# A change to a kernel

A Trainium2 kernel in raw Bass. Each change is traced through the code before it is run; then its result is given, and at the end why.

## The inputs

From the reference program:

~~~python
D_MODEL = 2048
BATCH = 1
SEQ = 256
DEPTH = 1
CHUNK = 64
EPS = 1e-6
A_HEADS = 8
A_DK = 128
A_DV = 128
A_CONV = 4
A_QK = A_HEADS * A_DK
A_V = A_HEADS * A_DV
B_HEADS = 4
B_DK = 128
B_DV = 256
B_GATE_RANK = 16
B_GATE_NORM = 16.0
B_QK = B_HEADS * B_DK
B_V = B_HEADS * B_DV
N_GROUPS = 4
EXP_PER_GROUP = 8
N_EXPERTS = N_GROUPS * EXP_PER_GROUP
TOPK_IN_GROUP = 2
D_FF_EXPERT = 512
ROW_BLOCK = 128
IN_SPLITS = (A_QK, A_QK, A_V, A_V, A_HEADS, A_HEADS,
             B_QK, B_QK, B_V, B_V, B_GATE_RANK, D_MODEL, D_MODEL)
IN_COLS = 2 * A_QK + 2 * A_V + 2 * A_HEADS + 2 * B_QK + 2 * B_V + B_GATE_RANK + 2 * D_MODEL
kernel_name = "hybrid_gdn_gla_hiermoe_block"
_drawn_inputs = setup_inputs
def setup_inputs(seed: int = 0) -> dict:
    key = jax.random.key(seed)
    ks = jax.random.split(key, 24)
    L, D = DEPTH, D_MODEL
    nrm = jax.random.normal
    dt = jnp.exp(jax.random.uniform(ks[4], (L, A_HEADS)) * (jnp.log(0.1) - jnp.log(0.001)) + jnp.log(0.001))
    return {
        "x": nrm(ks[0], (BATCH, SEQ, D), jnp.float32),
        "norm_mix": 1.0 + 0.01 * nrm(ks[1], (L, D)),
        "w_in": nrm(ks[2], (L, D, IN_COLS)) * D ** -0.5,
        "conv_a": nrm(ks[3], (L, A_CONV, 2 * A_QK + A_V)) * A_CONV ** -0.5,
        "a_log": jnp.log(jax.random.uniform(ks[5], (L, A_HEADS), minval=1.0, maxval=16.0)),
        "dt_bias": dt + jnp.log(-jnp.expm1(-dt)),
        "a_norm": 1.0 + 0.01 * nrm(ks[6], (L, A_DV)),
        "w_gk2": nrm(ks[7], (L, B_GATE_RANK, B_QK)) * B_GATE_RANK ** -0.5,
        "b_gk": 0.1 * nrm(ks[8], (L, B_QK)),
        "b_norm": 1.0 + 0.01 * nrm(ks[9], (L, B_DV)),
        "w_oa": nrm(ks[10], (L, A_V, D)) * A_V ** -0.5,
        "w_ob": nrm(ks[11], (L, B_V, D)) * B_V ** -0.5,
        "w_out": nrm(ks[12], (L, D, D)) * D ** -0.5,
        "norm_ffn": 1.0 + 0.01 * nrm(ks[13], (L, D)),
        "w_rg": nrm(ks[14], (L, D, N_GROUPS)) * D ** -0.5,
        "b_rg": 0.01 * nrm(ks[15], (L, N_GROUPS)),
        "w_re": nrm(ks[16], (L, D, N_GROUPS, EXP_PER_GROUP)) * D ** -0.5,
        "b_re": 0.01 * nrm(ks[17], (L, N_GROUPS, EXP_PER_GROUP)),
        "w1": nrm(ks[18], (L, N_EXPERTS, D, D_FF_EXPERT)) * D ** -0.5,
        "w3": nrm(ks[19], (L, N_EXPERTS, D, D_FF_EXPERT)) * D ** -0.5,
        "w2": nrm(ks[20], (L, N_EXPERTS, D_FF_EXPERT, D)) * D_FF_EXPERT ** -0.5,
        "norm_final": 1.0 + 0.01 * nrm(ks[21], (D,)),
    }
def setup_inputs(seed=0):
    import zlib
    import numpy as np
    out = dict(_drawn_inputs(seed))
    spreads = {}
    factors = {'norm_mix': 3.005,
     'a_norm': 8.0,
     'b_norm': 4.419,
     'norm_ffn': 3.853,
     'b_rg': 64.0,
     'b_re': 39.336,
     'norm_final': 30.522}
    for name, (base, spread) in spreads.items():
        noise = np.random.default_rng([zlib.crc32(name.encode()), seed]).standard_normal(out[name].shape)
        drawn = base * np.exp(spread * noise) if base else spread * noise
        out[name] = __import__('jax').numpy.asarray(drawn.astype(out[name].dtype))
    for name, factor in factors.items():
        out[name] = (out[name] * factor).astype(out[name].dtype)
    return out
~~~

## The kernel

This version passes the check below. Parts that the changes do not touch are left out, as marked.

~~~python
from contextlib import ExitStack
import concourse.bass as bass
from concourse import mybir
F32 = mybir.dt.float32
F32R = mybir.dt.float32r
I32 = mybir.dt.int32
ALU = mybir.AluOpType
ACT = mybir.ActivationFunctionType
AX = mybir.AxisListType
P = 128
D = 2048
SEQ = 256
NM = SEQ // P
KT = D // P
CB = 512
NC = D // CB
HT = KT // 2
# ... lines 18 to 24 stand in the diff
B_HEADS, B_DK, B_DV, RANK = 4, 128, 256, 16
GATE_NORM = 16.0
GH = 4
NG = A_HEADS // GH
GU = GH * NM
QSCALE = float(A_D) ** -0.5
# ... lines 31 to 44 left out
NE = GROUPS * EPG
FF = 512
FT = FF // P
CAP = 64
PAIRS = NE // 2
# ... lines 50 to 52 left out
BLOCKS = ([("gla", i, C_BQ + CB * i) for i in range(6)]
          + [("gdn0", i, c) for i, c in enumerate((C_AQ, C_AK, C_AV, C_AZ))]
          + [("gdn1", i, c + CB) for i, c in enumerate((C_AQ, C_AK, C_AV))]
          + [("gateB", i, C_MB + CB * i) for i in range(PRE)]
          + [("gdn1", 3, C_AZ + CB)]
          + [("gateA", i, C_MA + CB * i) for i in range(NC)])
RING_A = 3
NSPLIT = 2
RING_M = 16
MS = CT * CB
# ... lines 63 to 68 stand in the diff
             + [f"{w}{b}" for b in LEVELS[1:-1] for w in ("Y", "dU", "dT")]
             + ["Y64", "dU64", "wT", "u0", "S", "v1", "oi", "o", "oaT"])
STEPS = GLA_STEPS + [f"{s}.{g}" for g in range(NG) for s in GDN_STEPS]
FIRST_BLOCKS = 2
SPAN_BLOCKS = [7, 4 + PRE, 1 + NC]
# ... lines 74 to 96 left out
def build(nc, x, norm_mix, w_in, conv_a, a_log, dt_bias, a_norm, w_gk2, b_gk, b_norm, w_oa, w_ob, w_out,
          norm_ffn, w_rg, b_rg, w_re, b_re, w1, w3, w2, norm_final, y):
    x_v = x[0].rearrange("(m p) d -> p m d", p=P)
    y_v = y[0].rearrange("(m p) d -> p m d", p=P)
    win_v = w_in[0].rearrange("(p k) n -> p k n", k=KT)
    wout_v = w_out[0].rearrange("(k p) n -> p k n", p=P)
    woa_v = w_oa[0].rearrange("(k p) n -> p k n", p=P)
    wob_v = w_ob[0].rearrange("(k p) n -> p k n", p=P)
# ... lines 105 to 111 stand in the diff
            if name not in semaphores:
                semaphores[name] = ctx.enter_context(nc.semaphore(name))
            return semaphores[name]
        FREE = 53200
        ARENA = nc.sbuf_base + (-nc.sbuf_base) % 32
        arena = ctx.enter_context(nc.sbuf_tensor("arena", [P, FREE], F32))
        rounds_i = ctx.enter_context(nc.sbuf_tensor("rounds_i", [P, 2], I32))
        def cut(at, size):
            return arena[:, at:at + size], at + size
        def split_tensor(name, at, size):
            t = nc.alloc_sbuf_tensor_at(name, [P, size], F32R, offset=ARENA + 4 * at)
            return t[:, :]
# ... lines 124 to 127 left out
        OAB = H1 + KT * SEQ
        oaT_f, at = cut(OAB, A_HEADS * SEQ)
        obT_f, at = cut(at, A_HEADS * SEQ)
# ... lines 131 to 135 left out
        ringA, at = cut(RA, RING_A * CHUNK)
# ... lines 137 to 145 left out
        ringM = [arena[:, a:a + MS] for a in slot_at]
        consts = at
        x1 = arena[:, OAB:OAB + NM * D].rearrange("p (m d) -> p m d", m=NM)
        at = consts
        ident, at = cut(at, P)
        upT, at = cut(at, P)
        ones, at = cut(at, P)
        iota, at = cut(at, CAP)
# ... lines 154 to 157 left out
        wsm, at = cut(at, KT * (GROUPS + NE))
        cw, at = cut(at, 3 * A_HEADS * TAPS)
        zs, at = cut(at, NM * NSM)
        nmix, at = cut(at, KT)
        nffn, at = cut(at, KT)
        anorm, at = cut(at, 1)
        bnorm, at = cut(at, 2)
        bgk, at = cut(at, B_HEADS)
        alog, at = cut(at, A_HEADS)
        dtb, at = cut(at, A_HEADS)
        half16 = NM * A_HEADS
        beta, at = cut(at, half16)
        gdec, at = cut(at, half16)
        xa, at = cut(at, half16)
        na, at = cut(at, half16)
        gcol, at = cut(at, half16)
        gdif, at = cut(at, half16)
        eg, at = cut(at, half16)
        ekd, at = cut(at, half16)
        bhalf, at = cut(at, half16)
        beg, at = cut(at, half16)
        ss1, at = cut(at, NM)
        rstd, at = cut(at, NM)
        rstdh, at = cut(at, NM)
        ssqk, at = cut(at, 16)
        rqk, at = cut(at, 16)
        rms, at = cut(at, 16)
        rmf, at = cut(at, 16)
        pw, at = cut(at, 16)
        ss2, at = cut(at, NM)
        rstd2, at = cut(at, NM)
        nfft, at = cut(at, KT)
        ssp, at = cut(at, NM * NC)
        brg, at = cut(at, GROUPS)
        bre, at = cut(at, NE)
# ... lines 193 to 196 left out
        at = RM
        Z1_AT = at
        Z1, at = cut(at, 6 * NM * CB)
# ... lines 200 to 221 left out
        def zsl(which, i):
# ... lines 223 to 226 left out
            base = {"gla": Z1, "gdn0": Z0, "gdn1": Z1}[which]
            return base[:, i * NM * CB:(i + 1) * NM * CB].rearrange("p (m n) -> p m n", m=NM)
        at = RM + EARLY_SLOTS * MS
        x1c = []
        for i in range(2):
            t, at = cut(at, CT * SEQ)
            x1c.append(t.rearrange("p (k t) -> p k t", k=CT))
        sqs, at = cut(at, CB)
        assert at <= RA, (at, RA)
        h2, _ = cut(H1, NM * D)
        h2 = h2.rearrange("p (m k c) -> p m k c", m=NM, k=KT)
        at = SPLIT0
        xeT = []
# ... lines 240 to 252 stand in the diff
        Mt, at = cut(at, NM * NE)
        assert at <= consts, (at, consts)
# ... lines 255 to 271 stand in the diff
        tb = arena[:, MRG:MRG + NM * CB].rearrange("p (m n) -> p m n", m=NM)
        tyb = arena[:, MRG + 1024:MRG + 2048].rearrange("p (m n) -> p m n", m=NM)
        psum = ctx.enter_context(nc.psum_tensor("psum", [P, 8 * CB], F32))
        def bank(i, n=CB):
            return psum[:, i * CB:i * CB + n]
        def pair(step):
            return psum[:, (4 + 2 * (STEPS.index(step) % 2)) * CB:(4 + 2 * (STEPS.index(step) % 2)) * CB + 2 * CB]
        def drained(step):
            base, _, g = step.partition(".")
            g = int(g or 0)
            if base[0] == "Y" and base != "Y1":
# ... lines 283 to 296 left out
        def wait(eng, what):
            eng.wait_ge(sem(what[0]), what[1])
# ... lines 299 to 313 left out
        class Splitter:
# ... lines 315 to 329 left out
            def before(self, step, most=CHUNKS):
                i = STEPS.index(step)
                end, last = chunks_before(i), chunks_before(i - 1) if i else 0
# ... lines 333 to 339 left out
        def _(sp):
            sp.dma_start(xs0[:, 0, :], x_v[:, 0, :]).then_inc(sem("x_in0"), 16)
            sp.dma_start(nmix, norm_mix[0].rearrange("(p k) -> p k", k=KT)).then_inc(sem("nmix_in"), 16)
            sp.dma_start(xs0[:, 1, :], x_v[:, 1, :]).then_inc(sem("x_in1"), 16)
            def load(x, src):
                if x >= RING_A:
                    sp.wait_ge(sem("w_lo"), x - RING_A + 1)
# ... lines 347 to 362 left out
            for c in range(NC):
                if c == 1:
                    wait(sp, ("o_lo", 2))
                    for m in range(NM):
                        sp.dma_start(x1[:, m, :], x_v[:, m, :]).then_inc(sem("x_back"), 16)
# ... lines 368 to 371 left out
            def load_pair(pair, n, u, lo, hi, first=False):
                for j in range(lo, hi):
                    part, e = divmod(j, 2)
                    v, q = ((w1_v, w3_v, w2_v)[part // 4], part % 4)
                    slot = (PER_PAIR * u + j) % RING_M
                    if not first:
                        sp.wait_ge(sem("slotM_free"), n * PER_PAIR + (PER_PAIR * u + j + 1))
                    sp.dma_start(ringM[slot], v[bass.ds(pair * 2 + e, 1), :, q * MS:(q + 1) * MS]
                                 .rearrange("a p n -> (a p) n")).then_inc(sem(f"slotM{slot // 2}"), 16)
            wait(sp, ("mT", NC))
            load_pair(0, 0, 0, 0, EARLY_SLOTS, first=True)
            wait(sp, ("w_lo", CHUNKS))
            load_pair(0, 0, 0, EARLY_SLOTS, EARLY_SLOTS + RING_A, first=True)
            wait(sp, ("chunk", CHUNKS))
            load_pair(0, 0, 0, EARLY_SLOTS + RING_A, RING_M - 1, first=True)
            wait(sp, ("ss2", 1))
            wait(sp, ("logits", NC))
            load_pair(0, 0, 0, RING_M - 1, RING_M, first=True)
            wait(sp, ("rounds_ready", 1))
# ... lines 391 to 419 stand in the diff
            def link(ins):
                links[0] += 1
                ins.then_inc(sem("pool_link"), 1)
                pool.wait_ge(sem("pool_link"), links[0])
            nc.gpsimd.memset(ident, 0.0)
            nc.gpsimd.memset(ones, 1.0)
            nc.gpsimd.memset(pw, -0.5)
            link(nc.gpsimd.memset(upT, 1.0))
            nc.gpsimd.affine_select(out=ident, in_=ident, compare_op=ALU.not_equal, fill=1.0, base=0,
                                    pattern=[[-1, P]], channel_multiplier=1).then_inc(sem("ident"), 1)
            link(nc.gpsimd.affine_select(out=upT, in_=upT, compare_op=ALU.is_ge, fill=0.0, base=0,
                                         pattern=[[1, P]], channel_multiplier=-1))
            def small(dst, src, name):
                pool.dma_start(dst, src, allow_slow_non_contiguous=True).then_inc(sem(name), 16)
# ... lines 434 to 446 left out
            def masks(upper):
# ... lines 448 to 450 left out
                for part in range(2):
                    for b in LEVELS:
                        mb = P // (2 * b)
                        if upper:
                            base, st = ((-1000, [[-2 * b, mb], [1000, 2], [0, b]]) if part == 0
                                        else (b - 1, [[2 * b, mb], [0, 2], [0, b]]))
                        else:
                            base, st = ((-b, [[-2 * b, mb], [-1000, 2], [0, b]]) if part == 0
# ... lines 459 to 474 left out
            nc.gpsimd.tensor_tensor(rmf[:, 0:8], rms[:, 0:8], pw[:, 0:8], ALU.pow).then_inc(sem("b_rf"), 1)
            wait(pool, ("attn", len(LEVELS)))
            masks(upper=False)
            for g in range(NG):
# ... lines 479 to 501 left out
                nc.gpsimd.tensor_tensor(rqk, ssqk, pw, ALU.pow).then_inc(sem("rqk"), 1)
# ... lines 503 to 536 left out
            wait(pool, ("ss2", 1))
            link(nc.gpsimd.tensor_scalar(ss2, ss2, 1.0 / D, EPS, ALU.mult, ALU.add))
            nc.gpsimd.tensor_tensor(rstd2, ss2, pw[:, 0:NM], ALU.pow).then_inc(sem("rstd2"), 1)
            wait(pool, ("rounds_ready", 1))
            rounds = pool.value_load(rounds_i[0:1, 0:1], min_val=1, max_val=SEQ // CAP)
# ... lines 542 to 544 left out
            with pool.Fori(0, rounds) as r:
                with pool.Fori(0, PAIRS) as p:
                    n = r * PAIRS + p
                    pool.wait_ge(sem("gath"), n * 4 + 4)
                    pool.wait_ge(sem("combT"), n + 1)
                    for m in range(NM):
                        i = nc.gpsimd.tensor_tensor(
                            s4[:, m], io, pos[:, bass.ds(m * NE + 2 * p, 2)].unsqueeze(2).to_broadcast([P, 2, CAP]),
                            ALU.subtract)
                    pool.drain()
                    nc.gpsimd.tensor_scalar(sel, sel, 0.0, None, ALU.is_equal).then_inc(sem("sel"), 1)
                    pool.wait_ge(sem("sel"), n + 1)
                    for m in range(NM):
                        i = nc.gpsimd.tensor_tensor(
                            g4[:, m], s4[:, m],
                            Wt[:, bass.ds(m * NE + 2 * p, 2)].unsqueeze(2).to_broadcast([P, 2, CAP]), ALU.mult)
                    i.then_inc(sem("selg"), 1)
# ... lines 562 to 578 stand in the diff
                act.wait_ge(sem(f"raw{x % RING_A}"), 16 * (x // RING_A + 1))
                if x >= NSPLIT:
                    act.wait_ge(sem("chunk"), x - NSPLIT + 1)
                nc.scalar.activation(w_hi[x % NSPLIT], ringA[:, x % RING_A, :], ACT.Copy).then_inc(sem("w_hi"), 1)
            def evac(b):
# ... lines 584 to 592 left out
                for m in range(NM):
                    if which in ("gateA", "gateB"):
                        j = nc.scalar.activation(dst[:, m, :], bank(2 * (b % 2) + m), ACT.Tanh,
                                                 scale=rstdh[:, m:m + 1])
                    else:
                        j = nc.scalar.activation(dst[:, m, :], bank(2 * (b % 2) + m), ACT.Copy,
                                                 scale=rstd[:, m:m + 1])
# ... lines 600 to 603 left out
            for m in range(NM):
                act.wait_ge(sem(f"x_in{m}"), 16)
                nc.scalar.activation(Z1[:, m * D:(m + 1) * D], xs0[:, m, :], ACT.Square,
                                     accum_out=ss1[:, m:m + 1]).then_inc(sem("ss1"), 1)
            sp_ = Splitter(high, evac)
            act.wait_ge(sem("nmix_in"), 16)
            for i in range(8):
                act.wait_ge(sem("xTp"), i + 1)
                for k in range(2):
                    j = nc.scalar.activation(hTh[:, 2 * i + k, :], bank(i)[:, k * SEQ:(k + 1) * SEQ], ACT.Copy,
                                             scale=nmix[:, 2 * i + k:2 * i + k + 1])
# ... lines 615 to 627 left out
            nc.scalar.activation(mh(beta), zs3[:, :, 0:A_HEADS], ACT.Tanh, scale=0.5).then_inc(sem("tbeta"), 1)
# ... lines 629 to 648 left out
            nc.scalar.activation(T_["bqT"], pair("bqT"), ACT.Copy, scale=QSCALE).then_inc(sem("bqT"), 1)
            for i, b in enumerate(LEVELS):
# ... lines 651 to 655 left out
                nc.scalar.activation(T_["bE"], T_["bE"], ACT.Exp, scale=1.0 / GATE_NORM).then_inc(sem("bE"), 1)
# ... lines 657 to 660 left out
            nc.scalar.activation(T_["bE"], T_["bE"], ACT.Exp, scale=1.0 / GATE_NORM).then_inc(sem("bE"), 1)
            result("kd")
            nc.scalar.activation(T_["kdtok"], pair("kd")[:, 0:512], ACT.Copy).then_inc(sem("kdtok"), 1)
            result("bS")
            nc.scalar.activation(T_["bS"], pair("bS"), ACT.Copy).then_inc(sem("bS"), 1)
            bg = Z1[:, 4 * 1024:6 * 1024]
            nc.scalar.activation(T_["bth"], bg, ACT.Tanh, scale=0.5).then_inc(sem("bth"), 1)
# ... lines 668 to 674 left out
            nc.scalar.activation(T_["bkT"], T_["bo"][:, 1024:2048], ACT.Square).then_inc(sem("b_sq"), 1)
            for g in range(NG):
# ... lines 677 to 683 left out
                for i, w in ((0, "zqT"), (2, "zvT")):
                    result(w + s)
                    nc.scalar.activation(zg[i][:, :, TAPS - 1:], pair(w + s).rearrange("p (h t) -> p h t", h=GH),
                                         ACT.Copy).then_inc(sem(w), 1)
# ... lines 688 to 690 left out
                for i in range(3):
                    for h in range(GH):
                        j = nc.scalar.activation(c[i].rearrange("p (h t) -> p h t", h=GH)[:, h, :],
                                                 zg[i][:, h, 0:SEQ], ACT.Copy,
                                                 scale=cwv[:, i, g * GH + h, 0:1])
                    j.then_inc(sem("tap0"), 1)
                for i in range(3):
                    sp_.before("ssq" + s, most=2 if i else 3)
                    act.wait_ge(sem("conv"), 3 * g + i + 1)
                    nc.scalar.activation(T_[f"zT{i}"][:, 0:1024], c[i], ACT.Tanh, scale=0.5).then_inc(sem("tconv"), 1)
                wait(act, ("Dn", g + 1))
                nc.scalar.activation(T_["Dm"], T_["Dm"], ACT.Exp, scale=-1.0).then_inc(sem("expD"), 1)
                wait(act, ("DTn", g + 1))
                nc.scalar.activation(T_["DT"], T_["DT"], ACT.Exp).then_inc(sem("expDT"), 1)
                for i in range(2):
                    act.wait_ge(sem("silu"), 3 * g + i + 1)
                    nc.scalar.activation(T_[f"zT{i}"][:, 0:1024], c[i], ACT.Square).then_inc(sem("sq"), 1)
                result("khT" + s)
                nc.scalar.activation(T_["zT1"][:, 0:1024], pair("khT" + s), ACT.Copy).then_inc(sem("khT"), 1)
                for i, b in enumerate(LEVELS[1:]):
                    result(f"Y{b}" + s)
                    nc.scalar.activation(T_["Y"], pair(f"Y{b}" + s), ACT.Copy).then_inc(sem("Y"), 1)
# ... lines 713 to 718 left out
                nc.scalar.activation(T_["T"][:, 0:512], pair("u0" + s)[:, 0:512], ACT.Copy).then_inc(sem("u0"), 1)
                result("S" + s)
                nc.scalar.activation(T_["aS"], pair("S" + s)[:, 0:512], ACT.Copy).then_inc(sem("a_S"), 1)
                result("v1" + s)
                nc.scalar.activation(T_["T"][:, 512:1024], pair("v1" + s)[:, 0:512], ACT.Copy).then_inc(sem("v1"), 1)
                nc.scalar.activation(T_["L1"], Zb[:, 3 * 1024:4 * 1024], ACT.Tanh, scale=0.5).then_inc(sem("tz"), 1)
                sp_.before("o" + s)
                wait(act, ("a_o", g + 1))
                nc.scalar.activation(T_["zT1"][:, 0:1024], T_["Y"], ACT.Square).then_inc(sem("a_sq"), 1)
# ... lines 728 to 730 left out
            for i, o in enumerate((oaT_f, obT_f)):
                nc.scalar.activation(o_hi[i], o, ACT.Copy).then_inc(sem("o_hi"), 1)
            def high_columns(j):
                c = MERGE[j][0]
                act.wait_ge(sem("mTp"), j + 1)
                nc.scalar.activation(hTh[:, CT * c:CT * (c + 1), :].rearrange("p k t -> p (k t)"),
                                     psum[:, 6 * CB:8 * CB], ACT.Copy, scale=0.5).then_inc(sem("mTh"), 1)
# ... lines 738 to 751 left out
            for c in range(NC):
                sp_.follow(min(CH_MERGE + BCH * (c + 1) + 1, CHUNKS))
                act.wait_ge(sem("x1"), 2 * (c + 1))
                for m in range(NM):
                    if c or m:
                        act.wait_ge(sem("sq2"), NM * c + m)
                    nc.scalar.activation(sqs, x1[:, m, c * CB:(c + 1) * CB], ACT.Square,
                                         accum_out=ssp[:, m * NC + c:m * NC + c + 1]).then_inc(sem("sq2"), 1)
                wait(act, ("x1Tp", c + 1))
                nc.scalar.activation(x1c[c % 2].rearrange("p k t -> p (k t)"), psum[:, 4 * CB:6 * CB], ACT.Copy)\
                    .then_inc(sem("x1T"), 1)
            wait(act, ("rstd2", 1))
            for m in range(NM):
                nc.scalar.activation(h2[:, m], x1[:, m, :].rearrange("p (c k) -> p k c", k=KT), ACT.Copy,
                                     scale=rstd2[:, m:m + 1]).then_inc(sem("h2"), 1)
            wait(act, ("r_d", 1))
            nc.scalar.activation(rt["ed"], rt["d"], ACT.Exp).then_inc(sem("r_exp"), 1)
            wait(act, ("r_dm", 1))
            nc.scalar.activation(rt["e2"], rt["dm"], ACT.Exp).then_inc(sem("r_exp"), 1)
            wait(act, ("rounds_ready", 1))
# ... lines 772 to 827 stand in the diff
            def link(ins):
                links[0] += 1
                ins.then_inc(sem("dve_link"), 1)
                dve.wait_ge(sem("dve_link"), links[0])
            tt = nc.vector.tensor_tensor
            ts = nc.vector.tensor_scalar
            stt = nc.vector.scalar_tensor_tensor
            def low(x):
                dve.wait_ge(sem("w_hi"), x + 1)
                tt(w_lo[x % NSPLIT], ringA[:, x % RING_A, :], w_hi[x % NSPLIT].bitcast(F32), ALU.subtract)\
# ... lines 838 to 856 left out
            stt(na, xa, -1.0, xa, ALU.mult, ALU.min).then_inc(sem("na"), 1)
# ... lines 858 to 867 left out
            tt(gdif, pair("gc")[:, half16:2 * half16], gcol, ALU.subtract).then_inc(sem("gcol"), 1)
# ... lines 869 to 873 left out
            tt(b4, pair("gkT").rearrange("p (h t) -> p h t", h=B_HEADS),
               bgk.unsqueeze(2).to_broadcast([P, B_HEADS, SEQ]), ALU.add).then_inc(sem("gkx"), 1)
            dve.wait_ge(sem("gkx"), 1)
            stt(T_["bE"], T_["bT"], -1.0, T_["bT"], ALU.mult, ALU.min).then_inc(sem("gkn"), 1)
# ... lines 878 to 893 left out
            def add_level(i):
# ... lines 895 to 899 left out
                tt(T_["attn"], T_["attn"], T_["btmp"], ALU.add).then_inc(sem("attn"), 1)
                dve.wait_ge(sem("attn"), i + 1)
            for i, b in enumerate(LEVELS):
# ... lines 903 to 911 left out
                tt(eup, bup, ref, ALU.subtract).then_inc(sem("bdist"), 1)
# ... lines 913 to 942 left out
            ts(rms[:, 0:8], rms[:, 0:8], 1.0 / B_DV, EPS, ALU.mult, ALU.add).then_inc(sem("b_ms"), 1)
# ... lines 944 to 952 left out
            for i in range(2):
                result(f"obT{i}")
                for hf in range(2):
                    src = pair(f"obT{i}").rearrange("p (h f t) -> p h f t", h=2, f=2)[:, :, hf, :]
# ... lines 957 to 959 left out
            for g in range(NG):
# ... lines 961 to 983 left out
                for w in range(3):
                    dve.wait_ge(sem("tap0"), 3 * g + w + 1)
                    c4 = c[w].rearrange("p (h t) -> p h t", h=GH)
                    for k in range(1, TAPS):
                        if k < 3:
                            sp_.before("ssq" + s, most=1)
                        for h in range(GH):
                            wk = cwv[:, w, g * GH + h, k:k + 1]
                            src = zg[w][:, h, k:k + SEQ]
# ... lines 993 to 1000 left out
                ts(ssqk, pair("ssq" + s)[:, 0:16], 4 * EPS, None, ALU.add).then_inc(sem("ssqk"), 1)
                wait(dve, ("rqk", g + 1))
                result("ktok" + s)
                tt(units(T_["zT0"][:, 0:1024]), units(pair("ktok" + s)),
                   rqk[:, 8:16].unsqueeze(2).to_broadcast([P, GU, P]), ALU.mult).then_inc(sem("ktok"), 1)
# ... lines 1006 to 1016 left out
                stt(units(T_["U"]), units(pair("Y1" + s)), -1.0, idb, ALU.mult, ALU.add).then_inc(sem("U"), 1)
                stt(units(T_["T"]), units(T_["gB"]), -1.0, idb, ALU.mult, ALU.add).then_inc(sem("T"), 1)
                for i, b in enumerate(LEVELS[1:]):
# ... lines 1020 to 1023 left out
                    tt(T_["U"], T_["U"], pair(f"dU{b}" + s), ALU.subtract).then_inc(sem("U"), 1)
                    if b != 64:
                        dve.wait_ge(sem("T"), 6 * g + i + 1)
                        tt(T_["T"], T_["T"], pair(f"dT{b}" + s), ALU.subtract).then_inc(sem("T"), 1)
                    sp_.rest()
                result("oi" + s)
                tt(units(T_["inter"], GH), units(pair("oi" + s)[:, 0:512], GH),
                   mh(eg)[:, 1, hs_g].unsqueeze(2).to_broadcast([P, GH, P]), ALU.mult).then_inc(sem("inter"), 1)
# ... lines 1032 to 1039 left out
                nc.vector.reduce_sum(rms[:, 0:8], units(T_["zT1"][:, 0:1024]), axis=AX.X).then_inc(sem("a_ms"), 1)
# ... lines 1041 to 1051 left out
            for i, o in enumerate((oaT_f, obT_f)):
                dve.wait_ge(sem("o_hi"), i + 1)
                tt(o_lo[i], o, o_hi[i].bitcast(F32), ALU.subtract).then_inc(sem("o_lo"), 1)
            def low_columns(j):
                c = MERGE[j][0]
                dve.wait_ge(sem("mTh"), j + 1)
                stt(hTl[:, CT * c:CT * (c + 1), :].rearrange("p k t -> p (k t)"), psum[:, 6 * CB:8 * CB], 0.5,
                    hTh[:, CT * c:CT * (c + 1), :].rearrange("p k t -> p (k t)").bitcast(F32), ALU.mult,
                    ALU.subtract).then_inc(sem("mT"), 1)
            for j, (c, a_at, b_at, end) in enumerate(MERGE):
# ... lines 1062 to 1070 left out
                dve.wait_ge(sem("chunk"), end)
# ... lines 1072 to 1081 left out
                tt(gateA[:, :, cs], gateA[:, :, cs], tyb, ALU.add).then_inc(sem("merged"), 1)
# ... lines 1083 to 1087 left out
            for c in range(NC):
# ... lines 1089 to 1091 left out
                for m in range(NM):
                    if c == 0 and m == 0:
                        dve.wait_ge(sem("x_back"), 16 * NM)
                    tt(x1[:, m, cs], bank(2 * (c % 2) + m), x1[:, m, cs], ALU.add).then_inc(sem("x1"), 1)
            dve.wait_ge(sem("sq2"), NM * NC)
            nc.vector.reduce_sum(ss2, ssp.rearrange("p (m c) -> p m c", m=NM), axis=AX.X).then_inc(sem("ss2"), 1)
            dve.wait_ge(sem("small_in"), SMALL)
            dve.wait_ge(sem("logits"), NC)
# ... lines 1100 to 1111 left out
            wait(dve, ("rstd2", 1))
# ... lines 1113 to 1117 left out
            tt(m_(rt["d"]), m_(rt["lg"]), spread(rt["gm"], GROUPS), ALU.subtract).then_inc(sem("r_d"), 1)
# ... lines 1119 to 1133 left out
            tt(rt["dm"], rt["m2"], rt["m1"], ALU.subtract).then_inc(sem("r_dm"), 1)
# ... lines 1135 to 1151 left out
            tt(mge(Wt), m_(rt["ws"]).unsqueeze(2).to_broadcast([P, NM, GROUPS, EPG]), fg4, ALU.mult)
# ... lines 1153 to 1155 left out
            link(ts(pos, pos, 1.0, None, ALU.subtract))
            link(nc.vector.reduce_max(rt["mx"], bank(2, NE), axis=AX.X))
            ts(rt["c1"], rt["mx"], float(CAP), None, ALU.is_gt)
            ts(rt["c2"], rt["mx"], float(2 * CAP), None, ALU.is_gt)
            link(ts(rt["c3"], rt["mx"], float(3 * CAP), 1.0, ALU.is_gt, ALU.add))
            link(tt(rt["c1"], rt["c1"], rt["c2"], ALU.add))
# ... lines 1162 to 1175 stand in the diff
                dve.wait_ge(sem("hs"), n + 1)
# ... lines 1177 to 1208 stand in the diff
            def done(step, ins):
                ins.then_inc(sem(full(step)[0]), 1)
            def open_pair(step):
                i = STEPS.index(step)
                if i >= 2:
                    wait(pe, drained(STEPS[i - 2]))
            def chunk(x, m_banks, lhs, k0, start, stop):
                pe.wait_ge(sem("w_lo"), x + 1)
                wh, wl = w_hi[x % NSPLIT], w_lo[x % NSPLIT]
                for m in range(NM):
                    for k in range(CT):
                        cs, ms = slice(k * CB, (k + 1) * CB), slice(m * P, (m + 1) * P)
# ... lines 1221 to 1233 left out
            pe.wait_ge(sem("ident"), 1)
# ... lines 1235 to 1342 left out
            for j in range(2):
                st = f"obT{j}"
                open_pair(st)
                for h in range(2):
                    for f in range(2):
                        for n in range(NM):
                            src = T_["bo"][:, n * 1024 + (2 * j + h) * B_DV + f * P:][:, 0:P]
# ... lines 1350 to 1471 left out
            def transpose_x1(c):
                pe.wait_ge(sem("x1"), 2 * (c + 1))
                if c:
                    wait(pe, ("x1T", c))
                else:
                    wait(pe, ("gyb", NC))
# ... lines 1478 to 1490 left out
            for c in range(NC):
                if c >= 2:
                    pe.wait_ge(sem("x1"), 2 * (c - 1))
                elif c == 1:
                    pe.wait_ge(sem("gya"), NC)
                else:
                    pe.wait_ge(sem("tb"), NC - PRE)
# ... lines 1498 to 1517 left out
            mm(bank(2, NE), ones, Mt[:, NE:2 * NE], start=False, stop=True).then_inc(sem("ranks"), 1)
            wait(pe, ("rounds_ready", 1))
            wait(pe, ("h2", 2))
            pe.sem_inc(sem("slotM_free"), RING_M)
            pe.sem_inc(sem("gath"), 4)
            pe.sem_inc(sem("combT"), 1)
            pe.sem_inc(sem("xadd"), 8)
            more_rounds = pe.value_load(rounds_i[0:1, 1:2], min_val=0, max_val=SEQ // CAP - 1)
            def gather(n, b, first=False):
                if not first or b >= 2:
                    pe.wait_ge(sem("xe"), n * 4 + (b - 1))
                for k in range(4):
                    for m in range(NM):
                        i = mm(bank(2 + b % 2)[:, k * P:(k + 1) * P], h2[:, m, 4 * b + k, :],
                               sel[:, m * P:(m + 1) * P], start=(m == 0), stop=(m == NM - 1))
                i.then_inc(sem("gath"), 1)
# ... lines 1534 to 1566 stand in the diff
                    pe.wait_ge(sem(f"slotM{at % RING_M // 2}"), it * 96 + 32 * (at // RING_M + 1))
                    return [ringM[at % RING_M + e] for e in range(2)]
                pe.wait_ge(sem("xe"), n * 4 + 4)
                for w in range(2):
                    if w:
                        pe.wait_ge(sem("comb"), n + 1)
                    for q in range(4):
                        src = arrived(8 * w + 2 * q)
# ... lines 1575 to 1579 left out
                        i.then_inc(sem("slotM_free"), 2)
                if more:
                    pe.wait_ge(sem("sel"), n + 2)
                    gather(n + 1, 0)
                pe.wait_ge(sem("hid"), n + 1)
                for t in range(FT):
                    i = tr(bank(0)[:, t * P:(t + 1) * P], hid[:, t::FT], ident)
                i.then_inc(sem("actT"), 1)
                if more:
                    weights_in(n + 1)
# ... lines 1590 to 1597 stand in the diff
                        for e in range(2):
                            i = mm(bank(4 + k)[e * CAP:(e + 1) * CAP, :],
                                   aT[:, t * P + e * CAP:t * P + (e + 1) * CAP], src[e][:, k * CB:(k + 1) * CB],
                                   start=(t == 0), stop=(t == FT - 1))
# ... lines 1602 to 1618 stand in the diff
            weights_in(0)
            with pe.Fori(0, more_rounds * (PAIRS // UNROLL) + (PAIRS // UNROLL - 1)) as i:
                for u in range(UNROLL):
                    expert_pair(i * UNROLL + u, i, u, True)
            end = more_rounds * (PAIRS // UNROLL) + (PAIRS // UNROLL - 1)
            expert_pair(more_rounds * PAIRS + (PAIRS - 2), end, 0, True)
            expert_pair(more_rounds * PAIRS + (PAIRS - 1), end, 1, False)
_INS = ["x", "norm_mix", "w_in", "conv_a", "a_log", "dt_bias", "a_norm", "w_gk2", "b_gk", "b_norm", "w_oa", "w_ob",
        "w_out", "norm_ffn", "w_rg", "b_rg", "w_re", "b_re", "w1", "w3", "w2", "norm_final"]
def kernel(**inputs):
# ... lines 1629 to 1634 left out
    for name in _INS:
        a = _np.ascontiguousarray(inputs[name])
        arrays[f"in_{name}"] = a
        args.append(nc.dram_tensor(f"in_{name}", a.shape, _mybir.dt.from_np(a.dtype), kind="ExternalInput").ap())
    args.append(nc.dram_tensor("out_y", (1, SEQ, D), _mybir.dt.float32, kind="ExternalOutput").ap())
# ... lines 1640 to 1642 left out
~~~

## The check

Each version is built for the chip and then run in the instruction-level simulator with its race detector on. The run must end, and the outputs must be finite and agree with the reference within bounds. A version can fail by a data race, a semaphore race, a deadlock, NaN or inf, wrong values, a read of memory that it has not written, or a refusal by the build. The simulator fills memory that was never written with NaN and refuses most reads of bytes that still belong to an earlier tile.

## Change 1, to the kernel above

~~~diff
--- before.py
+++ after.py
@@ -18,7 +18,6 @@
 SLOT = HT * CB
 CT = 4
 CHUNK = CT * CB
-HALF = D // 2
 BCH = KT // CT
 EPS = 1e-6
 A_HEADS, A_D, TAPS = 8, 128, 4
@@ -63,6 +62,7 @@
 PER_PAIR = 24
 UNROLL = 2
 EARLY_SLOTS = 10
+COMB_BANK = [4, 4, 6, 4]
 GLA_STEPS = (["small", "cw", "smallT", "blrT", "gc", "gkT", "bqT", "bkT", "lv_eye"]
              + [f"lv{b}" for b in LEVELS] + ["kd", "bS", "bo0", "bo1", "obT0", "obT1"])
 GDN_STEPS = (["zqT", "zkT", "zvT", "gcb", "ssq", "ktok", "vtok", "khT", "A", "PT", "Y1"]
@@ -105,7 +105,6 @@
     w1_v = w1[0].rearrange("e (p k) f -> e p (k f)", k=KT)
     w3_v = w3[0].rearrange("e (p k) f -> e p (k f)", k=KT)
     w2_v = w2[0].rearrange("e (p t) n -> e p (t n)", t=FT)
-    w2_h = w2[0].rearrange("e (p t) n -> e p t n", t=FT)
     with ExitStack() as ctx:
         semaphores = {}
         def sem(name):
@@ -240,13 +239,17 @@
         for i in range(2):
             t, at = cut(at, KT * P)
             xeT.append(t.rearrange("p (k s) -> p k s", k=KT))
-        Ysb, at = cut(at, D)
+        y_hi, y_lo = [], []
+        for i in range(2):
+            y_hi.append(split_tensor(f"y_hi{i}", at, CB))
+            y_lo.append(split_tensor(f"y_lo{i}", at + CB, CB))
+            at += 2 * CB
         aT, at = cut(at, FT * P)
         hid, at = cut(at, FF)
         comb = []
         for i in range(2):
-            t, at = cut(at, SEQ)
-            comb.append(t)
+            comb.append(split_tensor(f"comb{i}", at, SEQ))
+            at += SEQ
         sel, at = cut(at, NM * P)
         pos, at = cut(at, NM * NE)
         Wt, at = cut(at, NM * NE)
@@ -255,17 +258,15 @@
         selg, at = cut(RM + (EARLY_SLOTS + 1) * MS, NM * P)
         assert at <= RA, (at, RA)
         nfin, junk = ringM[0], arena[:, slot_at[1]:slot_at[3]]
-        xn = ringM[3].rearrange("p (m n) -> p m n", m=NM)
         at = MASKS
         rt = {}
         for n, s in [("lg", 8), ("le", 64), ("gm", 2), ("d", 8), ("ed", 8), ("den", 2), ("pt", 2), ("eq", 16),
                      ("cum", 16), ("fg", 8), ("pr", 64), ("ls", 16), ("m1", 2), ("d1", 16), ("f1", 16), ("ls2", 16),
                      ("m2", 2), ("d2", 16), ("f2", 16), ("dm", 2), ("e2", 2), ("s2", 2), ("r2", 2), ("w1", 2),
                      ("w2", 2), ("fs", 16), ("ws", 16), ("wa", 16), ("mx", 1), ("c1", 1), ("c2", 1), ("c3", 1),
-                     ("rf", 1), ("ssq4", NM * (NC + 1))]:
+                     ("rf", 1), ("gate", 2)]:
             rt[n], at = cut(at, s)
         assert at <= MASKS + len(LEVELS) * P, at
-        ssq4 = rt["ssq4"].rearrange("p (m c) -> p m c", m=NM)
         o_hi = [split_tensor(f"o{b}_hi", TEMPS + 4096 * i, 2048) for i, b in enumerate("ab")]
         o_lo = [split_tensor(f"o{b}_lo", TEMPS + 4096 * i + 2048, 2048) for i, b in enumerate("ab")]
         MRG = TEMPS + 8192
@@ -391,29 +392,16 @@
             rounds = sp.value_load(rounds_i[0:1, 0:1], min_val=1, max_val=SEQ // CAP)
             load_pair(0, 0, 0, RING_M, PER_PAIR)
             load_pair(1, 0, 1, 0, PER_PAIR)
-            more_rounds = sp.value_load(rounds_i[0:1, 1:2], min_val=0, max_val=SEQ // CAP - 1)
-            end = more_rounds * (PAIRS // UNROLL) + (PAIRS // UNROLL - 1)
-            with sp.Fori(1, end) as i:
+            with sp.Fori(1, rounds * (PAIRS // UNROLL)) as i:
                 with sp.Fori(i & (PAIRS // UNROLL - 1), (i & (PAIRS // UNROLL - 1)) + 1) as p:
                     for u in range(UNROLL):
                         load_pair(p * UNROLL + u, i * UNROLL, u, 0, PER_PAIR)
-            load_pair(PAIRS - 2, more_rounds * PAIRS + (PAIRS - 2), 0, 0, PER_PAIR)
-            load_pair(PAIRS - 1, more_rounds * PAIRS + (PAIRS - 2), 1, 0, 2 * RING_M - PER_PAIR + 8)
-            for j in range(16, PER_PAIR):
-                piece, e = divmod(j - 16, 2)
-                slot = (PER_PAIR + j) % RING_M
-                sp.wait_ge(sem("slotM_free"), more_rounds * (PAIRS * PER_PAIR) + ((PAIRS - 1) * PER_PAIR + j + 1))
-                sp.dma_start(ringM[slot].rearrange("p (t n) -> p t n", t=2),
-                             w2_h[2 * (PAIRS - 1) + e, :, 2 * (piece % 2):2 * (piece % 2) + 2,
-                                  (piece // 2) * HALF:(piece // 2 + 1) * HALF]).then_inc(sem(f"slotM{slot // 2}"), 16)
-            sp.wait_ge(sem("slotM_free"), more_rounds * (PAIRS * PER_PAIR) + (PAIRS * PER_PAIR + RING_M - 8))
+            sp.wait_ge(sem("slotM_free"), rounds * (PER_PAIR * PAIRS) + (2 * RING_M - PER_PAIR))
             sp.dma_start(nfin, norm_final.partition_broadcast(P)).then_inc(sem("nfin_in"), 16)
             for m in range(NM):
-                for h, name in enumerate(("y_lo", "y_hi")):
-                    wait(sp, (name, m + 1))
-                    sp.dma_start(y_v[:, m, h * HALF:(h + 1) * HALF], x1[:, m, h * HALF:(h + 1) * HALF])\
-                        .then_inc(sem("y_out"), 16)
-            sp.wait_ge(sem("y_out"), 32 * NM)
+                wait(sp, ("y_ready", m + 1))
+                sp.dma_start(y_v[:, m, :], x1[:, m, :]).then_inc(sem("y_out"), 16)
+            sp.wait_ge(sem("y_out"), 16 * NM)
         @block.gpsimd
         def _(pool):
             links = [0]
@@ -562,17 +550,9 @@
                 pool.drain()
                 nc.gpsimd.tensor_scalar(pos, pos, float(-CAP), None, ALU.add)
                 pool.drain()
-            more_rounds = pool.value_load(rounds_i[0:1, 1:2], min_val=0, max_val=SEQ // CAP - 1)
-            more_rounds = pool.value_load(rounds_i[0:1, 1:2], min_val=0, max_val=SEQ // CAP - 1)
-            pool.wait_ge(sem("nfin_in"), 16)
-            for m in range(NM):
-                pool.wait_ge(sem("xadd"), more_rounds * (8 * PAIRS) + (8 * PAIRS + m + 1))
-                nc.gpsimd.tensor_tensor(xn[:, m, 0:CB], x1[:, m, 0:CB], nfin[:, 0:CB], ALU.mult)\
-                    .then_inc(sem("xn_pool"), 1)
-            for m in range(NM):
-                pool.wait_ge(sem("ss4"), m + 1)
-                nc.gpsimd.tensor_tensor(rstd2[:, m:m + 1], ss2[:, m:m + 1], pw[:, 0:1], ALU.pow)\
-                    .then_inc(sem("rstd3"), 1)
+            wait(pool, ("ss4", 1))
+            link(nc.gpsimd.tensor_scalar(ss2, ss2, 1.0 / D, EPS, ALU.mult, ALU.add))
+            nc.gpsimd.tensor_tensor(rstd2, ss2, pw[:, 0:NM], ALU.pow).then_inc(sem("rstd3"), 1)
         @block.scalar
         def _(act):
             def high(x):
@@ -772,56 +752,37 @@
             more_rounds = act.value_load(rounds_i[0:1, 1:2], min_val=0, max_val=SEQ // CAP - 1)
             def weights_out(n, u):
                 act.wait_ge(sem("combT"), n + 2)
-                nc.scalar.activation(comb[u], bank(1, SEQ), ACT.Copy).then_inc(sem("comb"), 1)
-            def gate_and_transpose(n):
+                nc.scalar.activation(comb[u], bank(1, SEQ), ACT.Copy)
+                nc.scalar.activation(rt["gate"][:, u:u + 1], bank(1)[:, SEQ:SEQ + 1], ACT.Copy)\
+                    .then_inc(sem("comb"), 1)
+            def expert_pair(n, u, more):
                 act.wait_ge(sem("slotM_free"), n * PER_PAIR + RING_M + 8)
                 nc.scalar.activation(hid, bank(0), ACT.Tanh, scale=0.5).then_inc(sem("hth"), 1)
                 act.wait_ge(sem("actT"), n + 1)
                 nc.scalar.activation(aT, bank(0), ACT.Copy).then_inc(sem("aT"), 1)
-            def expert_pair(n, u):
-                gate_and_transpose(n)
-                weights_out(n + 1, 1 - u)
+                if more:
+                    weights_out(n + 1, 1 - u)
                 for k in range(NC):
                     if k < NC - 1:
                         act.wait_ge(sem("down"), n * (NC - 1) + k + 1)
                     else:
                         act.wait_ge(sem("slotM_free"), n * PER_PAIR + (RING_M + PER_PAIR))
-                    nc.scalar.activation(Ysb[:, k * CB:(k + 1) * CB], bank(4 + k), ACT.Copy).then_inc(sem("yev"), 1)
+                    if k >= 2:
+                        act.wait_ge(sem("cmb"), n * 8 + 2 * k - 2)
+                    nc.scalar.activation(y_hi[k % 2], bank(4 + k), ACT.Copy, scale=rt["gate"][:, u:u + 1])\
+                        .then_inc(sem("yev"), 1)
             weights_out(0, 0)
             with act.Fori(0, more_rounds * (PAIRS // UNROLL) + (PAIRS // UNROLL - 1)) as i:
                 for u in range(UNROLL):
-                    expert_pair(i * UNROLL + u, u)
-            expert_pair(more_rounds * PAIRS + (PAIRS - 2), 0)
-            last = more_rounds * PAIRS + (PAIRS - 1)
-            gate_and_transpose(last)
-            def squares(k, m):
-                act.wait_ge(sem("xadd"), last * 8 + (8 + 2 * k + m + 1))
-                nc.scalar.activation(junk[:, (2 * k + m) * CB:(2 * k + m + 1) * CB], x1[:, m, k * CB:(k + 1) * CB],
-                                     ACT.Square, scale=float(D) ** -0.5,
-                                     accum_out=ssq4[:, m, k:k + 1]).then_inc(sem("ss3"), 1)
-            def evict(k):
-                if k % 2 == 0:
-                    act.wait_ge(sem("down"), last * (NC - 1) + k // 2 + 1)
-                else:
-                    act.wait_ge(sem("slotM_free"), last * PER_PAIR + (RING_M + 16 + 4 * (k // 2 + 1)))
-                nc.scalar.activation(Ysb[:, k * CB:(k + 1) * CB], bank(4 + k), ACT.Copy).then_inc(sem("yev"), 1)
-            evict(0)
-            evict(1)
-            squares(0, 0)
-            squares(0, 1)
-            evict(2)
-            squares(1, 0)
-            evict(3)
-            squares(1, 1)
-            for k in range(2, NC):
+                    expert_pair(i * UNROLL + u, u, True)
+            expert_pair(more_rounds * PAIRS + (PAIRS - 2), 0, True)
+            expert_pair(more_rounds * PAIRS + (PAIRS - 1), 1, False)
+            for k in range(NC):
                 for m in range(NM):
-                    squares(k, m)
-            act.wait_ge(sem("xn_pool"), NM)
-            act.wait_ge(sem("xn_dve"), NM)
-            for m in range(NM):
-                act.wait_ge(sem("rstd3"), m + 1)
-                nc.scalar.activation(x1[:, m, 0:HALF], xn[:, m], ACT.Copy, scale=rstd2[:, m:m + 1])\
-                    .then_inc(sem("y_lo"), 1)
+                    act.wait_ge(sem("xadd"), more_rounds * (8 * PAIRS) + (8 * PAIRS + 2 * k + m + 1))
+                    nc.scalar.activation(junk[:, (2 * k + m) * CB:(2 * k + m + 1) * CB], x1[:, m, k * CB:(k + 1) * CB],
+                                         ACT.Square, accum_out=ssp[:, m * NC + k:m * NC + k + 1])\
+                        .then_inc(sem("ss3"), 1)
         @block.vector
         def _(dve):
             links = [0]
@@ -1162,14 +1123,11 @@
             stt(rounds_i[:, 1:2], rt["c3"], -1.0, rt["c1"], ALU.add, ALU.add)
             tt(rounds_i[:, 0:1], rt["c1"], rt["c3"], ALU.add).then_inc(sem("rounds_ready"), 1)
             dve.wait_ge(sem("rounds_ready"), 1)
-            nc.vector.memset(ssq4[:, :, NC:NC + 1], EPS)
             more_rounds = dve.value_load(rounds_i[0:1, 1:2], min_val=0, max_val=SEQ // CAP - 1)
-            def gathered(n, u):
-                for b in range(4):
-                    dve.wait_ge(sem("gath"), n * 4 + (b + 5))
-                    tt(xeT[u][:, 4 * b:4 * b + 4, :], bank(2 + b % 2).rearrange("p (k s) -> p k s", k=4),
-                       nffn[:, 4 * b:4 * b + 4].unsqueeze(2).to_broadcast([P, 4, P]), ALU.mult)\
-                        .then_inc(sem("xe"), 1)
+            def gathered(n, u, b):
+                dve.wait_ge(sem("gath"), n * 4 + (b + 5))
+                tt(xeT[u][:, 4 * b:4 * b + 4, :], bank(2 + b % 2).rearrange("p (k s) -> p k s", k=4),
+                   nffn[:, 4 * b:4 * b + 4].unsqueeze(2).to_broadcast([P, 4, P]), ALU.mult).then_inc(sem("xe"), 1)
             def expert_pair(n, u, more):
                 dve.wait_ge(sem("hth"), n + 1)
                 stt(hid, hid, 1.0, bank(0), ALU.add, ALU.mult).then_inc(sem("hs"), 1)
@@ -1177,32 +1135,36 @@
                 dve.wait_ge(sem("slotM_free"), n * PER_PAIR + 2 * RING_M)
                 tt(hid, hid, bank(1), ALU.mult).then_inc(sem("hid"), 1)
                 if more:
-                    gathered(n + 1, 1 - u)
-                base = 4 if more else 0
+                    for b in range(3):
+                        gathered(n + 1, 1 - u, b)
+                def low_part(k):
+                    dve.wait_ge(sem("yev"), n * NC + k + 1)
+                    stt(y_lo[k % 2], bank(4 + k), rt["gate"][:, u:u + 1], y_hi[k % 2].bitcast(F32), ALU.mult,
+                        ALU.subtract).then_inc(sem("ylo"), 1)
+                low_part(0)
+                low_part(1)
                 for k in range(NC):
-                    if k == 2 and not more:
-                        dve.wait_ge(sem("nfin_in"), 16)
-                        for m in range(NM):
-                            dve.wait_ge(sem("xadd"), n * 8 + (8 + NM + m + 1))
-                            tt(xn[:, m, CB:HALF], x1[:, m, CB:HALF], nfin[:, CB:HALF], ALU.mult)\
-                                .then_inc(sem("xn_dve"), 1)
                     for m in range(NM):
                         dve.wait_ge(sem("cmb"), n * 8 + (2 * k + m + 1))
-                        tt(x1[:, m, k * CB:(k + 1) * CB], x1[:, m, k * CB:(k + 1) * CB],
-                           bank(base + (2 * k + m) % 4), ALU.add).then_inc(sem("xadd"), 1)
-            gathered(0, 0)
+                        tt(x1[:, m, k * CB:(k + 1) * CB], x1[:, m, k * CB:(k + 1) * CB], bank(COMB_BANK[k] + m),
+                           ALU.add).then_inc(sem("xadd"), 1)
+                    if k < 2:
+                        low_part(k + 2)
+                    if more and k == 1:
+                        gathered(n + 1, 1 - u, 3)
+            for b in range(4):
+                gathered(0, 0, b)
             with dve.Fori(0, more_rounds * (PAIRS // UNROLL) + (PAIRS // UNROLL - 1)) as i:
                 for u in range(UNROLL):
                     expert_pair(i * UNROLL + u, u, True)
             expert_pair(more_rounds * PAIRS + (PAIRS - 2), 0, True)
             expert_pair(more_rounds * PAIRS + (PAIRS - 1), 1, False)
+            dve.wait_ge(sem("ss3"), NM * NC)
+            nc.vector.reduce_sum(ss2, ssp.rearrange("p (m c) -> p m c", m=NM), axis=AX.X).then_inc(sem("ss4"), 1)
+            dve.wait_ge(sem("nfin_in"), 16)
+            wait(dve, ("rstd3", 1))
             for m in range(NM):
-                dve.wait_ge(sem("ss3"), NM * NC - 1 + m)
-                nc.vector.reduce_sum(ss2[:, m:m + 1], ssq4[:, m], axis=AX.X).then_inc(sem("ss4"), 1)
-            for m in range(NM):
-                wait(dve, ("rstd3", m + 1))
-                stt(x1[:, m, HALF:D], x1[:, m, HALF:D], rstd2[:, m:m + 1], nfin[:, HALF:D], ALU.mult, ALU.mult)\
-                    .then_inc(sem("y_hi"), 1)
+                stt(x1[:, m, :], x1[:, m, :], rstd2[:, m:m + 1], nfin, ALU.mult, ALU.mult).then_inc(sem("y_ready"), 1)
         @block.tensor
         def _(pe):
             mm, tr = nc.tensor.matmul, nc.tensor.transpose
@@ -1534,33 +1496,11 @@
             def weights_in(n):
                 pe.wait_ge(sem("selg"), n + 1)
                 for m in range(NM):
-                    i = tr(bank(1)[:, m * P:(m + 1) * P], selg[:, m * P:(m + 1) * P], ident)
+                    tr(bank(1)[:, m * P:(m + 1) * P], sel[:, m * P:(m + 1) * P], ident)
+                for m in range(NM):
+                    i = mm(bank(1)[:, SEQ:SEQ + 1], selg[:, m * P:(m + 1) * P], ones[:, 0:1], start=(m == 0),
+                           stop=(m == NM - 1))
                 i.then_inc(sem("combT"), 1)
-            def last_down(n, u, arrived):
-                def combine(k):
-                    pe.wait_ge(sem("yev"), n * NC + (k + 1))
-                    for m in range(NM):
-                        j = 2 * k + m
-                        if j >= 4:
-                            pe.wait_ge(sem("xadd"), n * 8 + (j + 5))
-                        mm(bank(j % 4), comb[u][:, m * P:(m + 1) * P], Ysb[:, k * CB:(k + 1) * CB], start=True,
-                           stop=True).then_inc(sem("cmb"), 1)
-                for piece in range(4):
-                    src = arrived(16 + 2 * piece)
-                    half, tp = divmod(piece, 2)
-                    for k in range(2):
-                        for t in range(2):
-                            for e in range(2):
-                                i = mm(bank(4 + 2 * half + k)[e * CAP:(e + 1) * CAP, :],
-                                       aT[:, (2 * tp + t) * P + e * CAP:(2 * tp + t) * P + (e + 1) * CAP],
-                                       src[e][:, t * HALF + k * CB:t * HALF + (k + 1) * CB],
-                                       start=(tp == 0 and t == 0), stop=(tp == 1 and t == 1))
-                        if tp == 1 and k == 0:
-                            i.then_inc(sem("down"), 1)
-                    i.then_inc(sem("slotM_free"), 2)
-                    if piece:
-                        combine(piece - 1)
-                combine(NC - 1)
             def expert_pair(n, it, u, more):
                 def arrived(j):
                     at = PER_PAIR * u + j
@@ -1590,8 +1530,6 @@
                     gather(n + 1, 1)
                 pe.wait_ge(sem("aT"), n + 1)
                 pe.wait_ge(sem("xadd"), n * 8 + 8)
-                if not more:
-                    return last_down(n, u, arrived)
                 for t in range(FT):
                     src = arrived(16 + 2 * t)
                     for k in range(NC):
@@ -1602,17 +1540,19 @@
                         if t == FT - 1 and k < NC - 1:
                             i.then_inc(sem("down"), 1)
                     i.then_inc(sem("slotM_free"), 2)
-                for b in range(2, 4):
-                    gather(n + 1, b)
                 for k in range(NC):
+                    if more and k % 2 == 0:
+                        gather(n + 1, 2 + k // 2)
+                    pe.wait_ge(sem("ylo"), n * NC + (k + 1))
                     for m in range(NM):
-                        j = 2 * k + m
-                        if j < 4:
-                            pe.wait_ge(sem("yev"), n * NC + (j + 1))
-                        else:
-                            pe.wait_ge(sem("xadd"), n * 8 + (j + 5))
-                        mm(bank(4 + j % 4), comb[u][:, m * P:(m + 1) * P], Ysb[:, k * CB:(k + 1) * CB], start=True,
-                           stop=True).then_inc(sem("cmb"), 1)
+                        if k == 1:
+                            pe.wait_ge(sem("xadd"), n * 8 + (8 + m + 1))
+                        elif k == 3:
+                            pe.wait_ge(sem("xadd"), n * 8 + (8 + 2 + m + 1))
+                        ms = slice(m * P, (m + 1) * P)
+                        mm(bank(COMB_BANK[k] + m), comb[u][:, ms], y_hi[k % 2], start=True, stop=False)
+                        mm(bank(COMB_BANK[k] + m), comb[u][:, ms], y_lo[k % 2], start=False, stop=True)\
+                            .then_inc(sem("cmb"), 1)
             pe.wait_ge(sem("sel"), 1)
             for b in range(4):
                 gather(0, b, first=True)
~~~

### Trace

1. Hunks in order.
 - Constants: `HALF` goes, `COMB_BANK = [4, 4, 6, 4]` arrives, and the `w2_h` view goes.
 - SBUF: `Ysb` becomes `y_hi[0..1]`, `y_lo[0..1]` (F32R, 512 columns each), `comb` becomes F32R, `xn` and `ssq4` go, and `rt["gate"]` (2 columns) arrives.
 - SP: the tail of the weight loop is folded into `rounds * (PAIRS // UNROLL)`, and the stores wait on `y_ready`.
 - Pool: the final norm is one `ss4`/`rstd3` step.
 - ACT: `weights_out` also copies the gate; evacuations write `y_hi[k % 2]` scaled by the gate; squares go to `ssp`.
 - DVE: `gathered` takes `b`, `low_part` writes `y_lo` and increments `ylo`, adds read `bank(COMB_BANK[k] + m)`, and the final norm is one pass.
 - PE: `weights_in` transposes `sel` and multiplies `selg` by `ones[:, 0:1]`; `last_down` goes; the combine is a hi and a lo matmul into `bank(COMB_BANK[k] + m)`.

2. Space. `Ysb` held 2048 columns; four pieces of 512 hold 2048. `comb` keeps 2 x 256. In `rt`, `ssq4` (10) is replaced by 2. No growth.

3. Does the gate land on the right rows? `mm(bank(1)[:, SEQ:SEQ + 1], selg[:, m * P:(m + 1) * P], ones[:, 0:1], ...)` gives out[slot] as a sum over tokens, accumulated over m, so 128 partitions of slots (e * 64 + c). The down matmuls write partitions `e * CAP:(e + 1) * CAP`, the same rows. `start` clears only the written bits of bank 1, not the transposed data, by the PSUM page of the Trainium skill. Nothing accumulates on the transposes afterwards, so the values are right.

4. `sel` is now read by `weights_in(n)`. Can Pool overwrite it? For iteration n+1 Pool waits `gath` at (n+1)*4+4 and `combT` at n+2. With the initial 4 and 1 from PE, these mean gather(n) complete and `weights_in(n)` complete. Both waits precede the write of `s4`. `weights_in` itself waits `selg` n+1, which follows `sel` in Pool's data flow. Ordered.

5. Is `gate[1-u]` or `comb[1-u]` overwritten early? ACT writes them in pair n after `actT` n+1. PE gives that after `hid` n+1, which DVE gives after every `low_part` of pair n-1; PE's combines of pair n-1 precede it in PE order. Closed.

6. SP's counts. `slotM_free` starts at 16 and ends at 16 + rounds*384. The nfin load waits rounds*384 + 8. Slot 0's last use in a sequence of 384*rounds pieces is 16 from the end, which is free at rounds*384 + 1. The weight loop runs i from 1 with pair p = 2*(i & 7) + u, matching `PAIRS` = 16. The `junk` slots 1 and 2 are written only after the last pair's first `xadd`, which follows all its down matmuls.

7. Buffers `y_hi`/`y_lo`. For k = 2 ACT waits `cmb` n*8+2, meaning both combines of k = 0 done; for k = 3 it waits n*8+4. DVE's `low_part(2)` comes after its own waits of `cmb` n*8+1 and n*8+2, and `low_part(3)` after +3 and +4. The reuse of the SBUF pieces holds.

8. Now the PSUM banks. The down results for chunk k lie in `bank(4 + k)`: 4, 5, 6, 7. Readers: ACT's `activation(y_hi[k % 2], bank(4 + k), ...)` and DVE's `stt(y_lo[k % 2], bank(4 + k), ...)`. The combine writes k = 0: banks 4, 5; k = 1: 4, 5; k = 2: 6, 7; k = 3: 4, 5. Is each bank read out before the combine writes it?
 - Pair n = 0, k = 0. PE does `gather(1, 2)`, then `pe.wait_ge(sem("ylo"), 0 * 4 + 1)`. That value is reached when `low_part(0)` completes. No other wait stands before the m loop, since the `xadd` waits apply only to k = 1 and k = 3.
 - m = 0 writes bank 4: chunk 0 was read by ACT (`yev` 1, which `low_part(0)` waited for) and by `low_part(0)`. Fine.
 - m = 1 writes bank 5, which holds chunk 1. Its readers are ACT's `y_hi[1]` (increments `yev` to 2) and DVE's `low_part(1)` (waits `yev` 2, increments `ylo` to 2). PE has waited for `ylo` 1 only.

9. Could something else order that? `gather(1, 2)` waits `xe` at 1*4 + 1 = 5, an increment DVE makes before `low_part(0)`. `gathered(1, u, 2)` in DVE also precedes `low_part(0)`. PE's own matmuls into bank 4 say nothing of DVE's next instruction. `low_part(1)` stands behind `low_part(0)` in DVE's queue, so `ylo` 1 cannot imply it has finished; ACT's k = 1 evacuation is not implied either, as `low_part(0)` waits only for `yev` 1. So PE writes bank 5 while DVE may read it.

10. In time, this is a real overlap: when `low_part(0)` finishes, `low_part(1)` begins over 512 fp32 columns from PSUM, while PE needs only the two matmuls into bank 4 before it starts on bank 5. The PSUM page says a TensorE write and a VectorE read of one bank and quadrant together is a collision, and chunk 1's values would be overwritten before `y_lo[1]` is formed.

11. k = 2 repeats it. PE waits `ylo` n*4+3 and m = 1 writes bank 7, still to be read by `low_part(3)` (`ylo` n*4+4). For k = 1 and k = 3 the `xadd` waits, n*8+9, +10 and n*8+11, +12, cover the earlier adds from banks 4 and 5, so those are ordered.

12. Does a hang come earlier? PE's `gather(n+1, 2)` needs `xe` from gathered b = 0, and DVE's `gathered(n+1, ., 2)` then needs that gather; both precede `low_part`. `gather(n+1, 3)` needs `xe` from b = 1, and DVE asks for it after k = 1. No cycle.

13. Operands. ACT's `scale=rt["gate"][:, u:u + 1]` is a [128, 1] SBUF operand; `low_part` takes one tensor from PSUM and one from SBUF, within the VectorE rule. The F32R operands are written by ACT or DVE under that dtype. No refusal is visible.

14. Final norm: `ss3` counts 8, then `reduce_sum`, then Pool's mult/add and pow, `rstd3`, and DVE's `stt` into `x1`, `y_ready`. The chain is ordered.

15. Weighing: the only fault found is the unordered write of bank 5 (and 7) against reads on DVE and ACT. It is missing on every schedule from the first expert pair on, and wrong values would only follow from it. The forecast is a data race on PSUM.

Verdict before the run: it fails with a data race (chance of passing: 5 in 100).

### Result

The version failed with a data race.

~~~text
PsumBankConflict: PSUM bank conflict (core 0): PE WRITE(psum) and the earlier Activation READ(psum) both use PSUM bank 5, partitions 0-31, and nothing orders them: the earlier instruction is Activation instruction #308 and engine PE is only synchronized with Activation instructions through #307.
Prior Instruction I-1689 : ACT Activation wait:S[down]>=R[Activation_tmp_1686] out=[dt.float32r@y_hi1_57_set:[[512, 128], [1, 512]]] in=[dt.float32@psum_set+2560:[[4096, 128], [1, 512]], 0, dt.float32@arena_set+50515:[[53200, 128], [1, 1]], 0] func=ActivationFunctionType.Copy  update:S[yev]++1
Current Instruction I-7414 :  PE Matmult out=[dt.float32@psum_set+2560:[[4096, 128], [1, 512]]] in=[dt.float32r@y_hi0_55_set:[[512, 128], [1, 512]], dt.float32r@comb0_59_set+128:[[256, 128], [1, 128]]] start_tensor_calc=True stop_tensor_calc=False tile_size=(128, 128) tile_position=(0, 0) 
~~~

## Trying a fix

Step 9 found this fault: `PE WRITE(psum)` on bank 5 is the m = 1 combine, Activation instruction #308 is ACT's evacuation of chunk 1, and #307 that of chunk 0. The repair must make PE wait for both `low_part` calls of a bank pair; step 11's bank 7 needs the same.

~~~diff
--- before.py
+++ after.py
@@ -1544,5 +1544,5 @@
                     if more and k % 2 == 0:
                         gather(n + 1, 2 + k // 2)
-                    pe.wait_ge(sem("ylo"), n * NC + (k + 1))
+                    pe.wait_ge(sem("ylo"), n * NC + (2 * (k // 2) + 2))
                     for m in range(NM):
                         if k == 1:
~~~

The wait becomes 2, 2, 4, 4 above `n * NC`, so both readers of banks 4, 5 and of 6, 7 finish first. The new risk is a cycle at k = 2: `low_part(3)` needs the adds and `cmb` of k = 1, which PE issued earlier, and `gathered` with b = 3 comes after it, so none closes. What remains is a hidden fault, such as the gate matmul's `start` in bank 1 after the transposes. Chance of passing: 86 in 100.

The patched version passed the check.

The run confirms that waiting for `ylo` 2 and 4 clears the conflict, without the feared cycle or a refusal over bank 1; the patched version was not run on a chip. The patch cures the fault and keeps the whole change. It gives up some overlap: among others, the m = 0 matmuls into banks 4 and 6 at k = 0 and k = 2 can no longer run beside `low_part(1)` and `low_part(3)`. The printed code shows no other place to mend.

## Why change 1 failed

The rule is that a write to a PSUM bank must be ordered against every read by another engine of the same bank and 32-partition quadrant: here, after the reads that evacuate the down results. It comes from the message and from the PSUM page of the Trainium skill, which says that colliding engines are not arbitrated and get an error and wrong data. In the earlier kernel, in every pair but the last, which combined into banks 0 to 3, each first combine write to a bank waited for that bank's own `yev`, `n * NC + (j + 1)`. An overlap on a chip is harmful.

The trace in hindsight. The forecast was right. Steps 8 and 9 decided it. Step 10 dwells on the DVE read; the message reports the Activation one, which step 9 also gave. Step 11's second place, bank 7 at k = 2, was not reported by the run; the code bears it out, and the same repaired line orders it in the patched version. The patched version settles steps 12 and 13 for this check: no hang and no refusal.

To carry over. When an engine writes several PSUM banks in turn, check for each bank that the write is ordered after every earlier read of it by another engine in the same quadrant, especially where a change reuses the banks of results still being evacuated.
